# A change to a kernel

A Trainium2 kernel in Tile. Each change is traced through the code before it is run; then its result is given, and at the end why.

## The inputs

From the reference program:

~~~python
D_MODEL = 1024
BATCH = 1
SEQ = 512
DEPTH = 2
GRID_W = 64
CTX_LEN = 256
N_MOD = 9
FFN_HIDDEN = 2816
NORM_EPS = 1e-6
ROPE_THETA = 10000.0
Q_BLOCK = 128
DIFF_HEADS = 4
DIFF_HD = 64
MLA_HEADS = 4
MLA_Q_RANK = 256
MLA_KV_RANK = 128
MLA_NOPE = 128
MLA_ROPE = 64
MLA_V = 128
MLA_SCALE = (MLA_NOPE + MLA_ROPE) ** -0.5
SSD_HEADS = 16
SSD_HD = 64
SSD_INNER = SSD_HEADS * SSD_HD
SSD_GROUPS = 4
SSD_STATE = 128
SSD_CONV = 5
SSD_CHUNK = 128
NA_HEADS = 8
NA_HD = 64
NA_WIN_R = 8
NA_WIN_C = 16
DIFF_W = DIFF_HEADS * 2 * DIFF_HD
MLA_OUT = MLA_HEADS * MLA_V
AB_SIZES = (DIFF_W, DIFF_W, DIFF_W, MLA_Q_RANK, MLA_KV_RANK, MLA_ROPE)
IN_AB = DIFF_W * 3 + MLA_Q_RANK + MLA_KV_RANK + MLA_ROPE
MIX_AB = DIFF_W + MLA_OUT
SSD_CONV_CH = SSD_INNER + 2 * SSD_GROUPS * SSD_STATE
NA_W = NA_HEADS * NA_HD
CD_SIZES = (SSD_INNER, SSD_CONV_CH, 2 * SSD_HEADS, NA_W, NA_W, NA_W)
IN_CD = SSD_INNER + SSD_CONV_CH + 2 * SSD_HEADS + 3 * NA_W
MIX_CD = SSD_INNER + NA_W
~~~

The reference program's inputs, by name, type and shape:

~~~text
x: float32 [1, 512, 1024]
c: float32 [1, 1024]
ctx: float32 [1, 256, 1024]
c_ctx: float32 [1024]
w_mod: float32 [2, 1024, 9216]
b_mod: float32 [2, 9216]
g_ffn1: float32 [2, 1024]
w_ffn1_in: float32 [2, 1024, 5632]
w_ffn1_out: float32 [2, 2816, 1024]
g_mix: float32 [2, 1024]
g_ffn2: float32 [2, 1024]
w_ffn2_in: float32 [2, 1024, 5632]
w_ffn2_out: float32 [2, 2816, 1024]
ab_w_in: float32 [1, 1024, 1984]
ab_lam_q1: float32 [1, 64]
ab_lam_k1: float32 [1, 64]
ab_lam_q2: float32 [1, 64]
ab_lam_k2: float32 [1, 64]
ab_g_subln: float32 [1, 128]
ab_g_q: float32 [1, 256]
ab_w_uq: float32 [1, 256, 768]
ab_g_kv: float32 [1, 128]
ab_w_ukv: float32 [1, 128, 1024]
ab_w_out: float32 [1, 1024, 1024]
cd_w_in: float32 [1, 1024, 4640]
cd_conv_w: float32 [1, 5, 2048]
cd_conv_b: float32 [1, 2048]
cd_dt_bias: float32 [1, 2, 16]
cd_a_log: float32 [1, 2, 16]
cd_d_skip: float32 [1, 2, 16]
cd_g_norm: float32 [1, 1024]
cd_rpb: float32 [1, 8, 15, 31]
cd_w_out: float32 [1, 1536, 1024]
g_final: float32 [1024]
~~~

## The kernel

This version passes the check below. Parts that the changes do not touch are left out, as marked.

~~~python
import math
from contextlib import ExitStack, nullcontext
import numpy as np
import concourse.bass as bass
import concourse.tile as tile
from concourse import mybir
F32 = mybir.dt.float32
F32R = mybir.dt.float32r
BF16 = mybir.dt.bfloat16
AF = mybir.ActivationFunctionType
ALU = mybir.AluOpType
AX = mybir.AxisListType
P = 128
D = 1024
KD = D // P
NX = 512
NC = 256
T = NX + NC
# ... lines 19 to 21 left out
GRID_W = 64
SLOT = 776
NU = 38
STREAMS = ((0, 0, NX), (1, NX, NC))
FINE = ((0, 0, 256), (0, 256, 256), (1, NX, NC))
def fine(streams):
    return FINE if len(streams) == 2 else FINE[:2]
class Acc:
    def __init__(self, parts):
        self.parts = parts
    def at(self, m, c0, n):
        for (p0, ap) in self.parts:
            if p0 <= c0 and c0 + n <= p0 + ap.shape[-1]:
                return ap[:m, c0 - p0:c0 - p0 + n]
        raise AssertionError
    def pieces(self, total):
        out = []
        for (p0, ap) in self.parts:
            n = min(ap.shape[-1], total - p0)
            if n > 0:
                out.append((p0, n, ap[:, :n]))
        return out
# ... lines 44 to 47 left out
class Hybrid:
    def __init__(self, es, tc, a):
# ... lines 50 to 53 left out
        self.pwh = pool("wh", 4)
        self.pe = pool("e", 2)
        self.pu = pool("u", NU)
        self.psm = pool("sm", 6)
        self.pps = pool("ps", 2, space=bass.MemoryType.PSUM)
# ... lines 59 to 65 stand in the diff
    def u(self, n=T, dt=F32, name="u"):
        t = self.pu.tile([P, SLOT], dt, tag="u", name=name)
        return t[:, :n]
    def sm(self, n, name, bufs=None, dt=F32):
        k = {} if bufs is None else {"bufs": bufs}
        return self.psm.tile([P, n], dt, tag=f"sm_{name}", name=name, **k)
    def ps(self, name="ps"):
        return self.pps.tile([P, 1024], F32, tag="ps", name=name)
    def pb(self, name="pb"):
        return self.ppb.tile([P, 512], F32, tag="pb", name=name)
    def wraw(self, src):
        n = src.shape[-1]
        r = self.pwr.tile([P, 1024], F32, tag="wr", name="wraw")[:, :n]
        if self.held:
            self.held -= 1
            with self.tc.issue_after(self.gate.ins):
# ... lines 82 to 85 left out
    def wload(self, src, pool=False):
        nc = self.nc
        n = src.shape[-1]
        r = self.wraw(src)
        H = self.pwh.tile([P, 1024], F32R, tag="wH", name="wH")[:, :n]
        L = self.pwh.tile([P, 1024], F32R, tag="wL", name="wL")[:, :n]
        nc.scalar.copy(H, r)
        (nc.gpsimd if pool else nc.vector).tensor_tensor(L, r, H.bitcast(F32), ALU.subtract)
        return H, L
    def wfeed(self, srcs):
        self.wsrcs.extend(srcs)
    def wahead(self, n):
        while len(self.wq) < n and self.wsrcs:
            self.wq.append(self.wload(self.wsrcs.pop(0)))
    def wtake(self, n):
        self.wahead(n)
        out, self.wq = self.wq[:n], self.wq[n:]
        return out
    def mm3(self, out, l, r, start, stop):
        mm = self.nc.tensor.matmul
        mm(out, l[0], r[0], start=start, stop=False)
        mm(out, l[0], r[1], start=False, stop=False)
        mm(out, l[1], r[0], start=False, stop=stop)
    def acc2(self, name):
        return Acc([(0, self.ps(name))])
    def acc2b(self, name):
        return Acc([(0, self.pb(name)), (NX, self.pb(name))])
    def accs(self, n, name):
        return [self.acc2(name) if i < 2 else self.acc2b(name) for i in range(n)]
    def proj_k(self, blocks, streams, rhs, nk, ready):
        for k in range(nk):
            next(ready)
            for acc, (WH, WL), w0, wk, m in blocks:
                lo = w0 + wk * k
                for (s, c0, n) in streams:
                    self.mm3(acc.at(m, c0, n), (WH[:, lo:lo + m], WL[:, lo:lo + m]),
                             (rhs[0][k][:, c0:c0 + n], rhs[1][k][:, c0:c0 + n]), k == 0, k == nk - 1)
    def proj(self, blocks, streams, rhs, nk, ks=None):
        for (s, c0, n) in streams:
            for k in ks or range(nk):
                for acc, (WH, WL), w0, wk, m in blocks:
                    lo = w0 + wk * k
                    self.mm3(acc.at(m, c0, n), (WH[:, lo:lo + m], WL[:, lo:lo + m]),
                             (rhs[0][k][:, c0:c0 + n], rhs[1][k][:, c0:c0 + n]), k == 0, k == nk - 1)
    def split(self, src, H, L, pool=False):
        nc = self.nc
        nc.scalar.copy(H, src)
        (nc.gpsimd if pool else nc.vector).tensor_tensor(L, src, H.bitcast(F32), ALU.subtract)
    def evac_split(self, src, H, L, scale=None):
        nc = self.nc
        if scale is None:
# ... lines 137 to 140 left out
            nc.vector.scalar_tensor_tensor(L, src, scale, H.bitcast(F32), ALU.mult, ALU.subtract)
    def tick(self, n):
        self.due += n
        while self.due >= 1 and self.bg:
# ... lines 145 to 174 stand in the diff
                self.filler = None
                return
            self.credit -= c
    def load(self):
        nc, a = self.nc, self.a
        c = self.pc
        self.cst = c.tile([P, CONST_COLS], F32, name="cst")
        nc.scalar.dma_start(self.cst, a["consts"])
# ... lines 183 to 193 left out
        self.mod = [c.tile([P, 9, KD, 2], F32, name=f"mod{l}") for l in range(2)]
        self.gsc = c.tile([P, 6, KD, 2], F32, name="gsc")
        self.half = c.tile([P, 4, KD, 2], F32, name="half")
# ... lines 197 to 214 left out
    def silu_rows(self):
        nc, a = self.nc, self.a
        self.cb = []
        for s in range(2):
            row = []
            for h in range(2):
# ... lines 221 to 223 left out
                row.append(t)
            self.cb.append(row)
    def mod_load(self, dt):
        self.wmod[dt] = []
        for k0, nk in ((0, 3), (3, 3), (6, 2)):
            r = self.u(nk * 256, name="wmod")
            self.gate = self.nc.sync.dma_start(r, self.a["wmodA"][dt][:, k0 * 256:(k0 + nk) * 256])
            self.wmod[dt].append((k0, nk, r))
    def mod_first(self, dt):
        nc = self.nc
        acc = self.pb("modacc")
        for k0, nk, r in self.wmod.pop(dt):
            for i in range(nk):
# ... lines 237 to 241 left out
        cp = self.pb("modcol")
        for j in range(2):
            nc.tensor.matmul(cp[:, 2 * j:2 * j + 2], s[:, j * 128:(j + 1) * 128], self.sel, start=True, stop=True)
        for j in range(2):
            nc.vector.tensor_scalar(self.mod[0][:, j, dt], cp[:, 2 * j:2 * j + 2], self.bmod[:, 0, j, dt:dt + 1], None, ALU.add)
        self.gscale(0, 0, dt)
    def gscale(self, l, which, dt=None):
        sl = slice(0, KD) if dt is None else slice(dt, dt + 1)
# ... lines 250 to 252 left out
        self.nc.vector.scalar_tensor_tensor(
            self.gsc[:, gi, sl, :ns], self.mod[l][:, 3 * which + 1, sl, :ns], 1.0,
            self.gcol[:, gi, sl].unsqueeze(2).to_broadcast([P, n, ns]), ALU.add, ALU.mult)
    def half_scale(self, l, which):
        i = l * 2 + which
        ns = 1 if l == 1 and which == 1 else 2
        self.nc.vector.tensor_scalar(self.half[:, i, :, :ns], self.mod[l][:, 2 + 6 * which, :, :ns], 0.5, None, ALU.mult)
    def mod_block(self, l, j, dt, streams):
# ... lines 261 to 263 left out
        acc = self.sm(4, "modp", 4)
        for s in streams:
# ... lines 266 to 269 left out
        for s in streams:
            nc.vector.scalar_tensor_tensor(self.mod[l][:, j, dt, s:s + 1], acc[:, 2 * s:2 * s + 1],
                                           self.bmod[:, l, j, dt:dt + 1], acc[:, 2 * s + 1:2 * s + 2], ALU.add, ALU.add)
    def queue_mods(self, l, js):
        self.silu_rows()
        both = lambda j: l == 0 or j < 5
        for j in js:
            for dt in range(KD):
                self.bg.append(lambda l=l, j=j, dt=dt: self.mod_block(l, j, dt, (0, 1) if both(j) else (0,)))
            if j % 3 == 1:
                self.bg.append(lambda l=l, j=j: self.gscale(l, j // 3))
            elif j in (2, 8):
                self.bg.append(lambda l=l, j=j: self.half_scale(l, j // 6))
    def rstd(self, srcs, c0, n, count, eps):
        nc = self.nc
        nt = n // P
        ss = self.pb("ss")
# ... lines 287 to 297 left out
    def spread(self, r, n):
        bc = self.pb("bc") if n <= 512 else self.ps("bc")
# ... lines 300 to 303 left out
        self.acc = self.u(T, name="acc")
        self.sql = self.u(T, name="sql")
    def norm_add(self, k, c0, n):
# ... lines 307 to 310 left out
        elif k == KD - 1:
# ... lines 312 to 316 left out
    def norm_next(self, l, which, streams):
        self.nrm = (l, which, fine(streams))
# ... lines 319 to 321 left out
        s, c0, n = self.nrm[2][ci]
        self.stats[ci] = self.rstd((self.acc, self.sql), c0, n, D, EPS)
    def norm_apply(self, ci):
        nc = self.nc
        l, which, chunks = self.nrm
        s, c0, n = chunks[ci]
        bc = self.spread(self.stats.pop(ci), n)
        if l is None:
# ... lines 330 to 334 left out
        if ci == 0:
            self.hH = [self.u(T, F32R, "hH") for _ in range(KD)]
            self.hL = [self.u(T, F32R, "hL") for _ in range(KD)]
# ... lines 338 to 344 left out
        for k in range(KD):
            t, shift = ts.pop(k), self.mod[l][:, shift_j, k, s:s + 1]
            H, L = self.hH[k][:, c0:c0 + n], self.hL[k][:, c0:c0 + n]
# ... lines 348 to 351 left out
    def head(self, blocks):
# ... lines 353 to 355 left out
        for ci, ch in enumerate(chunks):
            if ci < last:
                self.proj(blocks, [ch], h, KD)
                if ci == 0:
                    self.norm_apply(last)
            else:
                self.proj(blocks, [ch], h, KD, range(0, 4))
                for b in blocks:
                    self.proj([b], [ch], h, KD, range(4, KD))
    def norm_first(self):
        nc = self.nc
        self.hH = [self.u(T, F32R, "hH") for _ in range(KD)]
        self.hL = [self.u(T, F32R, "hL") for _ in range(KD)]
        nc.vector.tensor_tensor(self.acc, self.acc, self.sql, ALU.add)
        bc = self.spread(self.rstd((self.acc,), 0, T, D, EPS), T)
        def scaled(k):
            t = self.u(T, name="nt")
            for (s, c0, n) in STREAMS:
# ... lines 374 to 376 left out
        def ready():
# ... lines 378 to 381 left out
            for k in range(KD):
                t = ts.pop(0)
                for (s, c0, n) in STREAMS:
# ... lines 385 to 391 left out
                for (s, c0, n) in STREAMS:
                    H = self.hH[k][:, c0:c0 + n]
# ... lines 394 to 397 left out
    def resid(self, acc, d, ch, scal, norm):
        s, c0, n = ch
        xs = self.x[:, d, c0:c0 + n]
        self.nc.vector.scalar_tensor_tensor(xs, acc.at(P, c0, n), scal[:, d, s:s + 1], xs, ALU.mult, ALU.add)
        if norm and n == 256 and d >= KD - 3:
            self.norm_add(d, c0, n)
    def out_proj(self, nk, rhs, streams, scal, norm):
        if norm:
            self.norm_begin()
        ntail = 3 if norm else 0
        tot = sum(st[2] for st in streams)
        for d in range(KD - ntail):
            w = self.wtake(1)[0]
            self.wahead(1)
            acc = self.acc2("po")
            for st in streams:
                self.proj([(acc, w, 0, P, P)], [st], rhs, nk)
                self.resid(acc, d, st, scal, False)
            self.tick(self.rate)
            if norm:
                self.norm_add(d, 0, tot)
        if norm:
            self.norm_next(*norm)
            self.tick(1000)
            tail = range(KD - ntail, KD)
            w = self.wtake(ntail)
            accs = self.accs(ntail, "po")
            chunks = fine(streams)
            for ci, ch in enumerate(chunks):
                for i, d in enumerate(tail):
                    if ci and i == ntail - 1:
                        self.norm_stat(ci - 1)
                    self.proj([(accs[i], w[i], 0, P, P)], [ch], rhs, nk)
                    self.resid(accs[i], d, ch, scal, True)
                if ci:
                    self.norm_apply(ci - 1)
            self.wahead(1)
            self.norm_stat(len(chunks) - 1)
    def ffn_feed(self, l, which):
        win, wout = self.a[f"win{l}{which}"], self.a[f"wout{l}{which}"]
        f0 = 0
        for nf in (8, 7, 7):
            self.wfeed([win[2 * f0 + j] for j in range(2 * nf)])
            self.wfeed([wout[d][:, f0 * P:(f0 + nf) * P] for d in range(KD)])
            f0 += nf
    def ffn(self, l, which, streams, rate, norm, feed, ready=None):
# ... lines 444 to 447 left out
        for gi, nf in enumerate((8, 7, 7)):
            gH, gL = [], []
            pend = {}
            order = [(f0 + j, half) for j in range(nf) for half in range(2)]
            i = 0
            while i < len(order):
                head = gi == 0 and i == 0
                take = order[i:i + (3 if head else 1)]
# ... lines 456 to 459 left out
                with self.tc.issue_after(self.mark.ins) if head and ready is not None else nullcontext():
                    blocks = [(acc, w, 0, P, P) for acc, w in zip(accs, self.wtake(len(take)))]
# ... lines 462 to 468 left out
                else:
                    self.proj(blocks, streams, (self.hH, self.hL), KD)
                if head:
                    self.wahead(1)
                    if ready is not None:
                        self.queue_mods(0, range(2, 9))
                for acc, (f, half) in zip(accs, take):
                    if half == 0:
# ... lines 477 to 479 left out
                    else:
# ... lines 481 to 483 left out
                        H, L = self.u(n, F32R, "gH"), self.u(n, F32R, "gL")
                        self.split(g, H, L, pool=True)
                        gH.append(H)
                        gL.append(L)
# ... lines 488 to 490 left out
            self.out_proj(nf, (gH, gL), streams, self.half[:, 2 * l + which], norm if gi == 2 else None)
            f0 += nf
    def rope(self, acc, dst, scale):
        nc = self.nc
        for (c0, n, ap) in acc.pieces(T):
            nc.scalar.activation(dst[:, c0:c0 + n], ap, AF.Copy, scale=scale)
        rot = self.u(NX, name="rot")
        nc.vector.stream_shuffle(rot, dst[:, :NX], mask=ROT)
        nc.vector.tensor_tensor(rot, rot, self.rsin, ALU.mult)
        nc.vector.tensor_tensor(dst[:, :NX], dst[:, :NX], self.rcos, ALU.mult)
        nc.vector.tensor_tensor(dst[:, :NX], dst[:, :NX], rot, ALU.add)
    def rope_split(self, src, scale, name, put):
# ... lines 503 to 505 left out
        H, L = self.u(T, F32R, name + "H"), self.u(T, F32R, name + "L")
        self.split(f, H, L)
# ... lines 508 to 523 left out
        for hd in range(4):
# ... lines 525 to 529 left out
    def key_chunks(self, qt):
        return ((0, NX), (NX, NC)) if qt < 4 else ((NX, NC),)
    def mixer_ab(self):
        nc, a = self.nc, self.a
        h = (self.hH, self.hL)
        rt = self.u(NX, name="rcos")
        nc.sync.dma_start(rt, a["rope"][:, 0])
        self.rcos = rt
        rt = self.u(NX, name="rsin")
# ... lines 539 to 552 left out
        def block(i):
            w = self.wtake(1)[0]
            self.wahead(1)
            p = self.acc2("pq")
            self.proj([(p, w, 0, P, P)], STREAMS, h, KD)
            return p
        qk = {}
        def head_block(hd, which, acc=None):
            put = lambda v: qk.__setitem__((hd, which), v)
            acc = block(2 * hd + which) if acc is None else acc
            yield from self.rope_split(acc, 1.0 if which else 0.125, "qk"[which], put)
        cat = [None] * 8
        nc.vector.tensor_scalar(small[:, 4:5], small[:, 0:1], 1.0 - LAMBDA_INIT, None, ALU.mult)
        def to_cat(o, gcol, idx):
            H, L = self.u(T, F32R, "catH"), self.u(T, F32R, "catL")
            for (_, c0, n) in STREAMS:
                pt = self.pb("pt")
# ... lines 570 to 572 left out
        def turned(p, n):
            at = self.u(n * P, name="at")
            for t0 in range(0, n, 4):
                m = min(4, n - t0)
                pt = self.pb("pt")
                self.transposes(p[:, t0 * P:], m, pt)
                nc.scalar.copy(at[:, t0 * P:(t0 + m) * P], pt[:, :m * P])
            return at
        def pv(at, kts, v, hd):
            po = self.pb("po")
            for i, kt in enumerate(kts):
                nc.tensor.matmul(po[:, :P], at[:, i * P:(i + 1) * P], v[hd][:, kt],
                                 start=i == 0, stop=i == len(kts) - 1)
            return po[:, :P]
        ods, sss = {}, {}
        def diff(hd, qt):
# ... lines 589 to 598 left out
            for c in range(2):
                sc = self.ps("sc")
                rows = slice(64 * c, 64 * c + 64)
                for (c0, w) in self.key_chunks(qt):
                    self.mm3(sc[:, c0 - off:c0 - off + w], (q[0][rows, qs], q[1][rows, qs]),
                             (k[0][rows, c0:c0 + w], k[1][rows, c0:c0 + w]), True, True)
                pr.append(self.softmax_parts(sc, n * P))
            (p0, r0, s0), (p1, r1, _) = pr
# ... lines 607 to 610 left out
            at = turned(p0, n)
            yield
            po = pv(at, kts, vd, hd)
            nc.vector.tensor_scalar(o[:, qs], po, r0, None, ALU.mult)
# ... lines 615 to 627 left out
        def mla(hd, qt):
# ... lines 629 to 638 left out
            for (c0, w) in self.key_chunks(qt):
                out = sc[:, c0 - off:c0 - off + w]
                self.mm3(out, (qn[0][:, qs], qn[1][:, qs]), (kn[0][:, c0:c0 + w], kn[1][:, c0:c0 + w]), True, False)
                self.mm3(out, (qr[0][rows, qs], qr[1][rows, qs]), (kr[0][rows, c0:c0 + w], kr[1][rows, c0:c0 + w]), False, True)
            p, r, _ = self.softmax_parts(sc, n * P)
            yield
            at = turned(p, n)
            yield
            po = pv(at, kts, lat["v"], hd)
            nc.vector.tensor_scalar(o[:, qs], po, r, None, ALU.mult)
# ... lines 649 to 651 left out
        half_w = lambda half: lambda d: a["wabo"][d][:, half * 512:(half + 1) * 512]
        half_rhs = lambda half: ([c[0] for c in cat[4 * half:4 * half + 4]], [c[1] for c in cat[4 * half:4 * half + 4]])
        self.wfeed([a["wabqk"][3]] + [a["wabv"][i] for i in range(4)] + [a["wabqk"][i] for i in range(4, 12)]
                   + [a["wuq"][0], a["wukv"], a["wuq"][1]])
        accs = self.accs(3, "pq")
        self.head([(acc, w, 0, P, P) for acc, w in zip(accs, self.wtake(3))])
        items = [head_block(i // 2, i % 2, acc) for i, acc in enumerate(accs)] + [head_block(1, 1)]
        vd = [self.u(T, name="vh").rearrange("p (t e) -> p t e", e=P) for _ in range(4)]
        def values():
            vp = [self.ps("vp") for _ in range(2)]
            vb = [vp[0][:, 0:512], vp[0][:, 512:1024], vp[1][:, 0:512], vp[1][:, 512:1024], self.pb("vp"), self.pb("vp")]
            for kp in range(4):
                w = self.wtake(1)[0]
                self.wahead(1)
                for kk in range(2):
                    k = 2 * kp + kk
                    for t in range(6):
                        self.mm3(vb[t],
                                 (h[0][k][:, t * P:(t + 1) * P], h[1][k][:, t * P:(t + 1) * P]),
                                 (w[0][:, kk * 512:(kk + 1) * 512], w[1][:, kk * 512:(kk + 1) * 512]),
                                 k == 0, k == KD - 1)
            for t in range(6):
                self.head_values(vb[t], t, vd)
            yield
# ... lines 676 to 686 stand in the diff
                items.append(mla(hd, qt))
        items.append(lambda: self.fill_some(1000.0))
        self.pipeline(items)
        self.wfeed([half_w(i)(d) for i in range(2) for d in range(KD)])
        self.ffn_feed(0, 1)
        self.out_proj(4, half_rhs(0), STREAMS, self.mod[0][:, 5], None)
# ... lines 693 to 698 stand in the diff
            done = 0.0
            for k in range(nk):
                lo = w0 + wk * k
                self.mm3(acc[:, :n], (w[0][:, lo:lo + P], w[1][:, lo:lo + P]),
                         (rhs[0][k][:, c0:c0 + n], rhs[1][k][:, c0:c0 + n]), k == 0, k == nk - 1)
                done += 3 * n / 2400.0
                if done >= quantum and k < nk - 1:
                    yield done
                    done = 0.0
            evac(c0, n, acc[:, :n])
            yield done
    def rope_x(self, dst):
        nc = self.nc
        rot = self.u(NX, name="rot")
        nc.vector.stream_shuffle(rot, dst[:, :NX], mask=ROT)
        nc.vector.tensor_tensor(rot, rot, self.rsin, ALU.mult)
        nc.vector.tensor_tensor(dst[:, :NX], dst[:, :NX], self.rcos, ALU.mult)
        nc.vector.tensor_tensor(dst[:, :NX], dst[:, :NX], rot, ALU.add)
    def ab_fill(self, h, qk, small, lat):
        nc = self.nc
        def take():
            w = self.wtake(1)[0]
            self.wahead(1)
            return w
        def projected(w, w0, nk, rhs, scale, rope, put, name):
# ... lines 724 to 728 left out
            yield from self.pieces(w, w0, P, nk, rhs, 1.2, evac)
            if name is None:
                put(f)
                return
            H, L = self.u(T, F32R, name + "H"), self.u(T, F32R, name + "L")
            self.split(f, H, L)
            put((H, L))
        for hd in (2, 3):
            for wh in range(2):
                yield from projected(take(), 0, KD, h, 1.0 if wh else 0.125, True,
                                     lambda v, key=(hd, wh): qk.__setitem__(key, v), "qk"[wh])
        raw = []
        for i in range(2):
            yield from projected(take(), 0, KD, h, 1.0, False, raw.append, None)
# ... lines 743 to 750 left out
        def scaled(r, fs, gs):
            for (_, c0, n) in STREAMS:
# ... lines 753 to 755 left out
        def parts(fs, key):
            lat[key] = ([], [])
            for f in fs:
                H, L = self.u(T, F32R, "latH"), self.u(T, F32R, "latL")
                self.split(f, H, L)
                lat[key][0].append(H)
                lat[key][1].append(L)
        acc = squares(raw[:2])
        yield from projected(take(), 0, KD, h, 1.0, False, raw.append, None)
        rq = self.rstd((acc,), 0, T, 256, EPS)
        acc = squares(raw[2:])
        kr = projected(take(), 0, KD, h, 1.0, True, lambda v: lat.__setitem__("kr", v), "kr")
        for i in range(2):
            yield next(kr)
        scaled(rq, raw[:2], (small[:, 1:2], small[:, 2:3]))
        for i in range(2):
            yield next(kr)
        parts(raw[:2], "cq")
        rk = self.rstd((acc,), 0, T, P, EPS)
        yield next(kr)
        scaled(rk, raw[2:], (small[:, 3:4],))
        yield from kr
# ... lines 778 to 780 left out
        lat.update(qn=[], kn=[], qr=[], v=[self.u(T, name="vh").rearrange("p (t e) -> p t e", e=P) for _ in range(4)])
        wq, wkv, ckv = take(), take(), lat["ckv"]
        for t in range(6):
            vp = self.pb("pvm")
            ts = slice(t * P, (t + 1) * P)
            self.mm3(vp, (ckv[0][0][:, ts], ckv[1][0][:, ts]), (wkv[0][:, 512:1024], wkv[1][:, 512:1024]), True, True)
            self.head_values(vp, t, lat["v"])
            yield 0.65
        def query(b):
            H, L = self.u(T, F32R, "qnH"), self.u(T, F32R, "qnL")
            yield from self.pieces(wq, b * 256, P, 2, lat["cq"], 1.2, evac_to(H, L, MLA_SCALE))
            lat["qn"].append((H, L))
        for hd in range(4):
            if hd == 2:
                wq = take()
            yield from query(2 * (hd % 2))
            if hd % 2 == 0:
                yield from projected(wq, 256, 2, lat["cq"], MLA_SCALE, True, lat["qr"].append, "qr")
            H, L = self.u(T, F32R, "knH"), self.u(T, F32R, "knL")
            yield from self.pieces(wkv, hd * P, P, 1, ckv, 1.2, evac_to(H, L, None))
            lat["kn"].append((H, L))
    def mixer_cd(self):
# ... lines 803 to 808 left out
        yspill = self.pd.tile([KD, P, NX], F32, name="yspill")
        vspill = self.pd.tile([T, 512], F32, name="vspill")
        csd = self.pd.tile([4, 2, 16, P], F32, name="csd")
        def conv(acc_, bi, n, name):
            xp = self.u(SLOT, name="xp")
            nc.gpsimd.memset(xp[:, 0:2], 0.0)
            nc.gpsimd.memset(xp[:, 514:516], 0.0)
            nc.scalar.copy(xp[:, 2:514], acc_.at(P, 0, NX))
            if n > NX:
                nc.gpsimd.memset(xp[:, 772:774], 0.0)
                nc.scalar.copy(xp[:, 516:772], acc_.at(P, NX, NC))
            w = 770 if n > NX else NX
            acc = self.u(w, name="cv")
# ... lines 822 to 827 stand in the diff
            return acc
        def tcol(t):
            return t * P if t < 4 else 514 + (t - 4) * P
        def tok_transposes(y, name):
            o = self.u(T, name=name)
            for t0, n in ((0, 4), (4, 2)):
                pt = self.pb("ptt")
                for t in range(n):
                    nc.tensor.transpose(pt[:, t * P:(t + 1) * P], y[:, tcol(t0 + t):tcol(t0 + t) + P], self.ident)
# ... lines 837 to 848 stand in the diff
                grp[g]["bT"], grp[g]["b"] = y, o
# ... lines 850 to 860 stand in the diff
            return [xbc_done(0, kind, acc) for kind, acc in zip(kinds, accs)]
# ... lines 862 to 868 stand in the diff
                        self.mm3(pz[:, t * 256:(t + 1) * 256],
# ... lines 870 to 881 stand in the diff
        tt = self.pc.tile([P, 192], F32, name="dtv")
        dtt = self.pc.tile([P, 192], F32, name="dtt")
        cs = self.pc.tile([P, 2, 6, 16], F32, name="cs")
        ecs = self.pc.tile([P, 2, 6, 16], F32, name="ecs")
        etot = self.pc.tile([P, 2, 6, 16], F32, name="etot")
        wst = self.pc.tile([P, 2, 6, 16], F32, name="wst")
# ... lines 888 to 897 stand in the diff
            pt = self.pb("pdtt")
            for t in range(6):
                nc.tensor.transpose(pt[:, t * 32:(t + 1) * 32], dtT[:32, t * P:(t + 1) * P], self.ident[:32, :32])
            nc.vector.tensor_tensor(as6(tt), as6(pt[:, :192]), bc6(rows[:, 0]), ALU.add)
# ... lines 902 to 926 left out
            pcs = self.pb("pcs")
# ... lines 928 to 941 left out
            pct = self.pb("pct")
# ... lines 943 to 952 left out
        xcols = [self.x[:, k, NX:T] for k in range(KD)]
# ... lines 954 to 956 left out
        def states(g):
            xws = []
            for dr in range(2):
                xw = []
                for b in range(2):
                    w_ = self.u(T, name="xw")
                    w3 = w_.rearrange("p (t h d) -> p t h d", h=2, d=64)
                    sc = wst[:, dr, :, 4 * g + 2 * b:4 * g + 2 * b + 2].unsqueeze(3).to_broadcast([P, 6, 2, 64])
                    nc.vector.tensor_tensor(w3, x4(g)[b], sc, ALU.mult)
                    xw.append(w_)
                xws.append(xw)
            yield
            yield
            prev = [None, None]
            for i in range(5):
                for dr in range(2):
                    t = seqs[dr][i]
                    pst = self.pb("pst")
                    for b in range(2):
                        nc.tensor.matmul(pst[:, b * P:(b + 1) * P], grp[g]["b"][:, t * P:(t + 1) * P], xws[dr][b][:, t * P:(t + 1) * P],
                                         start=True, stop=True)
                    if i == 0:
                        S = self.u(256, name="S")
                        nc.scalar.copy(S, pst[:, :256])
                    else:
                        S = xcols[4 * dr + ((i - 1) if dr == 0 else (4 - i))]
                        S3 = S.rearrange("p (h d) -> p h d", d=64)
                        nc.vector.tensor_tensor(S3, prev[dr].rearrange("p (h d) -> p h d", d=64),
                                                etot[:, dr, t, hs(g)].unsqueeze(2).to_broadcast([P, 4, 64]), ALU.mult)
                        nc.vector.tensor_tensor(S, S, pst[:, :256], ALU.add)
                    prev[dr] = S
        gs = {}
        def chunk(g, t):
            if t == 0:
                gs[g] = ([self.u(512, name="y") for _ in range(2)], self.sm(4, "gss", 2), self.u(256, name="gnorm"))
# ... lines 992 to 996 left out
            E = self.pe.tile([P, 1024], F32, tag="E", name="E")
# ... lines 998 to 1003 left out
            pg = self.pb("pg")
# ... lines 1005 to 1017 left out
            po, py = self.pb("po"), self.pb("py")
            for dr in range(2):
                nc.tensor.matmul(po[:, dr * 256:(dr + 1) * 256], cT[:, ts], xcols[4 * dr + t], start=True, stop=True)
# ... lines 1021 to 1023 left out
            nc.vector.tensor_tensor(yd[:, :512].rearrange("p (d h q) -> p d h q", d=2, h=4),
                                    po.rearrange("p (d h q) -> p d h q", d=2, h=4),
# ... lines 1026 to 1044 left out
            for b in range(2):
                pt = self.pb("pyt")
# ... lines 1047 to 1050 left out
                nc.scalar.copy(o, pt)
                nc.sync.dma_start(yspill[2 * g + b], o)
        vgrid = vspill[0:NX].rearrange("(r c w) d -> c r w d", r=8, w=8)
        nqk, nsp, vpc, orow, oT = {}, {}, {}, {}, [None] * 4
        def na_v(half):
# ... lines 1056 to 1062 stand in the diff
                        out = px[:, t * 256:(t + 1) * 256] if t < 4 else pc[:, (t - 4) * 256:(t - 3) * 256]
# ... lines 1064 to 1069 stand in the diff
                    nc.vector.tensor_copy(v, px[:, 512:1024])
                else:
# ... lines 1072 to 1078 stand in the diff
                v = self.u(T, name="vt")
                for i, cb in enumerate(grp3):
                    dst = v[:, i * 256:(i + 1) * 256]
                    if cb < 7:
                        for j in range(2):
                            nc.sync.dma_start(dst[64 * j:64 * j + 64], vgrid[cb + j][:, :, cols])
                    else:
                        nc.sync.dma_start(dst, vspill[NX + (cb - 8) * P:NX + (cb - 7) * P, cols])
                    vpc[(half, cb)] = dst
# ... lines 1088 to 1096 stand in the diff
                                 p[:, 0:NX].rearrange("p (r c w) -> p c r w", r=8, w=8), AF.Copy, scale=1.0 if i % 2 else 0.125)
# ... lines 1098 to 1104 stand in the diff
            H, L = self.u(n, F32R, "nH"), self.u(n, F32R, "nL")
            self.split(f, H, L)
            nsp[i] = (H, L)
            if i % 2:
                hp = i // 2
                nsp[("b", hp)] = [self.u(T, name="rpb") for _ in range(2)]
                for e_ in range(2):
                    nc.sync.dma_start(nsp[("b", hp)][e_], a["rpb"][2 * hp + e_])
            yield
# ... lines 1114 to 1116 left out
        def na_unit(hp, gq):
# ... lines 1118 to 1121 left out
            for e_ in range(2):
# ... lines 1123 to 1125 left out
                self.mm3(sc2[:, e_, 0:256], l, (k[0][rows_, ks], k[1][rows_, ks]), True, True)
                self.mm3(sc2[:, e_, 256:512], l, (k[0][rows_, NX:T], k[1][rows_, NX:T]), True, True)
# ... lines 1128 to 1132 left out
            for e_ in range(2):
                p = self.u(512, name="np")
                nc.scalar.activation(p, sc2[:, e_], AF.Exp, bias=nm[:, e_:e_ + 1], scale=1.0, accum_out=s[:, e_:e_ + 1])
                ps.append(p)
# ... lines 1137 to 1140 left out
            for e_ in range(2):
                pt = self.pb("npt")
                self.transposes(ps[e_], 4, pt)
                at = self.u(512, name="nat")
                if e_:
                    nc.vector.tensor_copy(at, pt)
                else:
                    nc.scalar.copy(at, pt)
                ats.append(at)
# ... lines 1150 to 1152 left out
            po = self.pb("npo")
            vk = [vpc[(hp // 2, cb)] for cb in vkeys[gq] + (8, 9)]
            for e_ in range(2):
                c0 = (hp % 2) * P + e_ * 64
                for i in range(4):
                    nc.tensor.matmul(po[:, e_ * 64:(e_ + 1) * 64], ats[e_][:, i * P:(i + 1) * P], vk[i][:, c0:c0 + 64],
                                     start=i == 0, stop=i == 3)
            nc.vector.tensor_tensor(orow[hp][:, qs].rearrange("p (e d) -> p e d", d=64), po[:, :P].rearrange("p (e d) -> p e d", d=64),
# ... lines 1161 to 1164 left out
            pto = self.pb("pto")
            self.transposes(orow[hp], 4, pto)
            H, L = self.u(NX, F32R, "oH"), self.u(NX, F32R, "oL")
            pp = pto.rearrange("p (c r w) -> p r c w", r=8, w=8)
            nat = lambda ap: ap.rearrange("p (r c w) -> p r c w", r=8, w=8)
# ... lines 1170 to 1207 stand in the diff
        self.out = out
        self.load()
        self.silu_c()
        self.load_x()
# ... lines 1212 to 1218 left out
        self.ffn_feed(0, 0)
        self.ffn(0, 0, STREAMS, 1.0, (0, 1, STREAMS), lambda: self.wfeed([a["wabqk"][i] for i in range(3)]), ready)
        self.mixer_ab()
        self.queue_mods(1, range(0, 5))
        self.ffn(0, 1, STREAMS, 0.7, (1, 0, STREAMS), lambda: self.ffn_feed(1, 0))
        self.queue_mods(1, range(5, 9))
        self.ffn(1, 0, STREAMS, 0.6, (1, 1, STREAMS), lambda: self.wfeed([a["wxbc"][i] for i in (8, 0, 1)]))
        self.mixer_cd()
        self.ffn(1, 1, STREAMS[:1], 0, (None, None, STREAMS[:1]), lambda: None)
# ... lines 1228 to 1239 left out
def _rope():
    t = np.arange(NX)
# ... lines 1242 to 1251 left out
def _rpb_index():
# ... lines 1253 to 1259 left out
    for g, b0 in ((0, 0), (1, 1), (3, 4)):
        qcol = (16 * g + ql)[:, None]
        kcol = (8 * b0 + kb * 8 + kc8)[None]
        lo = np.clip(qcol - 8, 0, GRID_W - 16)
        ok = (kcol >= lo) & (kcol < lo + 16)
        ins.append(ok)
        dcs.append(np.where(ok, kcol - qcol + 15, 31))
    dc = np.stack(dcs, 1)
    return np.broadcast_to(dr[:, None], dc.shape), dc
def _layout(i):
    f = lambda v: np.ascontiguousarray(v)
    i = {k: np.asarray(v) for k, v in i.items()}
# ... lines 1272 to 1308 left out
    o["wxbc"] = colblk(cd[:, 1024:3072])
    o["wz"] = f(cd[:, :1024].reshape(2, 4, P, 4, 256).transpose(3, 0, 2, 1, 4).reshape(4, 2, P, 1024))
    o["wdt"] = f(cd[:, 3072:3104].reshape(KD, P, 32).transpose(1, 0, 2).reshape(P, 256))
    nqk = cd[:, 3104:4128].reshape(D, 2, 4, P).transpose(0, 2, 1, 3).reshape(D, 1024)
    o["wnqk"] = colblk(nqk)
    o["wnv"] = f(cd[:, 4128:4640].reshape(2, 4, P, 2, 256).transpose(3, 0, 2, 1, 4).reshape(2, 2, P, 1024))
# ... lines 1315 to 1322 left out
    o["wcdo1"] = f(wo[:1024].reshape(8, P, KD, P).transpose(2, 1, 0, 3).reshape(KD, P, 1024))
    o["wcdo2"] = f(wo[1024:].reshape(4, P, KD, P).transpose(2, 1, 0, 3).reshape(KD, P, 512))
# ... lines 1325 to 1328 left out
def kernel(**inputs):
    import concourse.bacc as _bacc
    from concourse.bass_utils import run_bass_kernel_spmd as _run
# ... lines 1332 to 1334 left out
    for name, v in arrays.items():
        feed[f"in_{name}"] = v
        args[name] = nc.dram_tensor(f"in_{name}", v.shape, mybir.dt.from_np(v.dtype), kind="ExternalInput").ap()
    out = nc.dram_tensor("out_y", (P, KD, NX), F32, kind="ExternalOutput").ap()
# ... lines 1339 to 1342 left out
    return np.ascontiguousarray(y.transpose(2, 1, 0).reshape(1, NX, D))
~~~

## The check

Each version is built for the chip and then run in the instruction-level simulator with its race detector on. The run must end, and the outputs must be finite and agree with the reference within bounds. A version can fail by a data race, a semaphore race, a deadlock, NaN or inf, wrong values, a read of memory that it has not written, or a refusal by the build. The simulator fills memory that was never written with NaN and refuses most reads of bytes that still belong to an earlier tile. Tile gives a tile its slot at its first write; tiles of one tag take their slots in the order in which the code first writes them, while other ready work may be reordered; a deadlock over slots is found when the kernel is built.

## Change 1, to the kernel above

~~~diff
--- before.py
+++ after.py
@@ -59,7 +59,7 @@
         self.ppb = pool("pb", 4, space=bass.MemoryType.PSUM)
         self.pd = pool("dr", 1, space=bass.MemoryType.DRAM)
         self.wmod = {}
-        self.filler, self.credit, self.share = None, 0.0, 0.0
+        self.active, self.filler, self.credit, self.share = [], None, 0.0, 0.0
         self.wsrcs, self.wq = [], []
         self.held = 0
         self.bg, self.due, self.rate = [], 0.0, 0.0
@@ -145,30 +145,32 @@
             self.due -= 1
             self.bg.pop(0)()
         self.due = min(self.due, 1.0)
+    def spawn(self, gen):
+        if next(gen, self) is not self:
+            self.active.append(gen)
+    def step(self):
+        stages = list(reversed(self.active))
+        for g in stages:
+            if next(g, self) is self:
+                self.active.remove(g)
+            self.fill_some(self.share / len(stages))
     def pipeline(self, items):
-        active = []
-        def step():
-            for g in list(reversed(active)):
-                try:
-                    next(g)
-                except StopIteration:
-                    active.remove(g)
-                self.fill_some()
         for it in items:
             if callable(it):
                 it()
             else:
-                active.append(it)
-                step()
-        while active:
-            step()
+                if it is not None:
+                    self.active.append(it)
+                self.step()
+        while self.active:
+            self.step()
     def fill_until(self, cond):
         while not cond():
             self.credit -= next(self.filler, 0.0)
-    def fill_some(self, cost=None):
+    def fill_some(self, cost):
         if self.filler is None:
             return
-        self.credit += self.share if cost is None else cost
+        self.credit += cost
         while self.credit > 0:
             c = next(self.filler, None)
             if c is None:
@@ -676,11 +678,11 @@
         items.append(values())
         items.append(lambda: self.start_fill(self.ab_fill(h, qk, small, lat)))
         for hd in range(4):
-            items.append(lambda s=(0.75, 0.9, 0.9, 0.8)[hd]: setattr(self, "share", s))
+            items.append(lambda s=(2.5, 3.0, 3.0, 2.7)[hd]: self.set_share(s))
             items.append(lambda hd=hd: self.fill_until(lambda: (hd, 1) in qk))
             for qt in range(6):
                 items.append(diff(hd, qt))
-        items.append(lambda: setattr(self, "share", 0.25))
+        items.append(lambda: self.set_share(0.8))
         for hd in range(4):
             items.append(lambda hd=hd: self.fill_until(lambda: len(lat.get("kn", ())) > hd))
             for qt in range(6):
@@ -693,6 +695,22 @@
         self.out_proj(4, half_rhs(1), STREAMS, self.mod[0][:, 5], (0, 2, STREAMS))
     def start_fill(self, gen):
         self.filler, self.credit = gen, 0.0
+    def set_share(self, s):
+        self.share = s
+    def quanta(self, blocks, streams, rhs, nk, quantum):
+        done = 0.0
+        for (_, c0, n) in streams:
+            for k in range(nk):
+                for acc, (WH, WL), w0, wk, m in blocks:
+                    lo = w0 + wk * k
+                    self.mm3(acc.at(m, c0, n), (WH[:, lo:lo + m], WL[:, lo:lo + m]),
+                             (rhs[0][k][:, c0:c0 + n], rhs[1][k][:, c0:c0 + n]), k == 0, k == nk - 1)
+                    done += 3 * n / 2400.0
+                if done >= quantum:
+                    yield done
+                    done = 0.0
+        if done:
+            yield done
     def pieces(self, w, w0, wk, nk, rhs, quantum, evac):
         for (_, c0, n) in STREAMS:
             acc = self.pb("pf")
@@ -822,6 +840,7 @@
             nc.scalar.activation(acc, xp[:, 2:2 + w], AF.Identity, scale=convw[:, bi, 2:3], bias=convw[:, bi, 5:6])
             for tap in (0, 1, 3, 4):
                 nc.vector.scalar_tensor_tensor(acc, xp[:, tap:tap + w], convw[:, bi, tap:tap + 1], acc, ALU.mult, ALU.add)
+            yield
             th = self.u(w, name="th")
             nc.scalar.activation(th, acc, AF.Tanh)
             nc.vector.scalar_tensor_tensor(acc, th, 1.0, acc, ALU.add, ALU.mult)
@@ -837,12 +856,15 @@
                 nc.scalar.copy(o[:, t0 * P:(t0 + n) * P], pt[:, :n * P])
             return o
         grp = [{"x": [None, None]} for _ in range(4)]
+        def take():
+            w = self.wtake(1)[0]
+            self.wahead(1)
+            return w
         def xbc_done(g, kind, p):
-            y = conv(p, {"b": 8 + g, "x0": 2 * g, "x1": 2 * g + 1, "c": 12 + g}[kind], NX if kind == "c" else T, kind)
+            y = yield from conv(p, {"b": 8 + g, "x0": 2 * g, "x1": 2 * g + 1, "c": 12 + g}[kind], NX if kind == "c" else T, kind)
             if kind == "c":
                 grp[g]["cT"] = y
                 return
-            yield
             yield
             o = tok_transposes(y, "tok")
             if kind == "b":
@@ -850,11 +872,9 @@
             else:
                 grp[g]["x"][int(kind[1])] = o
         def xbc(g, kind):
-            bi = {"b": 8 + g, "x0": 2 * g, "x1": 2 * g + 1, "c": 12 + g}[kind]
-            w = self.wload(a["wxbc"][bi])
             p = self.acc2("pxbc")
-            self.proj([(p, w, 0, P, P)], STREAMS[:1] if kind == "c" else STREAMS, h, KD)
-            yield from xbc_done(g, kind, p)
+            yield from self.quanta([(p, take(), 0, P, P)], STREAMS[:1] if kind == "c" else STREAMS, h, KD, 1.2)
+            self.spawn(xbc_done(g, kind, p))
         def xbc_first(kinds):
             accs = self.accs(3, "pxbc")
             self.head([(acc, w, 0, P, P) for acc, w in zip(accs, self.wtake(3))])
@@ -862,7 +882,7 @@
         def gate(g):
             pz = self.ps("pz")
             for hf in range(2):
-                w = self.wload(a["wz"][g, hf])
+                w = take()
                 for kk in range(4):
                     k = hf * 4 + kk
                     for t in range(4):
@@ -870,12 +890,12 @@
                                  (h[0][k][:, t * P:(t + 1) * P], h[1][k][:, t * P:(t + 1) * P]),
                                  (w[0][:, kk * 256:(kk + 1) * 256], w[1][:, kk * 256:(kk + 1) * 256]),
                                  k == 0 and t % 2 == 0, k == KD - 1 and t % 2 == 1)
+                    yield 1.3
             grp[g]["z"] = [self.u(512, name="z") for _ in range(2)]
             for i in range(2):
                 zi = grp[g]["z"][i]
                 nc.scalar.activation(zi, pz[:, i * 512:(i + 1) * 512], AF.Tanh, scale=0.5)
                 nc.vector.scalar_tensor_tensor(zi, zi, 1.0, pz[:, i * 512:(i + 1) * 512], ALU.add, ALU.mult)
-            yield
         as6 = lambda ap: ap.rearrange("p (t c) -> p t c", c=32)
         bc6 = lambda r: r.unsqueeze(1).to_broadcast([P, 6, 32])
         flat = lambda t: t.rearrange("p a b c -> p (a b c)")
@@ -888,10 +908,11 @@
         ldt = self.pc.tile([P, 192], F32, name="ldt")
         ldd = ldt.rearrange("p (t d c) -> p d t c", d=2, c=16)
         dtd = dtt.rearrange("p (t d c) -> p d t c", d=2, c=16)
-        def steps():
-            w = self.wload(a["wdt"])
+        def dt_proj():
             p = self.acc2("pdt")
-            self.proj([(p, w, 0, 32, 32)], STREAMS, h, KD)
+            yield from self.quanta([(p, take(), 0, 32, 32)], STREAMS, h, KD, 1.2)
+            self.spawn(steps(p))
+        def steps(p):
             dtT = self.u(T, name="dtT")
             nc.scalar.copy(dtT[:32], p.at(32, 0, T))
             yield
@@ -1056,7 +1077,7 @@
             px = self.ps("pvx")
             pc = self.pb("pvc")
             for hf in range(2):
-                w = self.wload(a["wnv"][half, hf])
+                w = take()
                 for kk in range(4):
                     k = hf * 4 + kk
                     for t in range(6):
@@ -1064,6 +1085,7 @@
                         self.mm3(out, (h[0][k][:, t * P:(t + 1) * P], h[1][k][:, t * P:(t + 1) * P]),
                                  (w[0][:, kk * 256:(kk + 1) * 256], w[1][:, kk * 256:(kk + 1) * 256]),
                                  k == 0 and t % 2 == 0, k == KD - 1 and t % 2 == 1)
+                    yield 1.92
             for j in range(3):
                 v = self.u(512, name="vn")
                 if j % 2:
@@ -1072,7 +1094,6 @@
                     nc.scalar.copy(v, pc if j else px[:, 0:512])
                 dst = vspill[j * 256:(j + 1) * 256, half * 256:(half + 1) * 256].rearrange("(t p) d -> p t d", p=P)
                 nc.sync.dma_start(dst, v.rearrange("p (t d) -> p t d", t=2))
-            yield
         def na_load(half):
             cols = slice(half * 256, (half + 1) * 256)
             for grp3 in ((0, 2, 1), (3, 5, 4), (6, 8, 9)):
@@ -1088,9 +1109,8 @@
             yield
         def na_proj(i):
             n = T if i % 2 else NX
-            w = self.wload(a["wnqk"][i])
             acc = self.acc2("pn")
-            self.proj([(acc, w, 0, P, P)], STREAMS if n > NX else STREAMS[:1], h, KD)
+            yield from self.quanta([(acc, take(), 0, P, P)], STREAMS if n > NX else STREAMS[:1], h, KD, 1.2)
             p = acc.parts[0][1]
             f = self.u(n, name="nf")
             nc.scalar.activation(f[:, 0:NX].rearrange("p (c r w) -> p c r w", c=8, w=8),
@@ -1098,7 +1118,6 @@
             if n > NX:
                 nc.scalar.copy(f[:, NX:T], p[:, NX:T])
             nqk[i] = f
-            yield
         def na_split(i):
             f = nqk.pop(i)
             n = T if i % 2 else NX
@@ -1170,38 +1189,67 @@
             nc.scalar.copy(nat(H), pp)
             nc.vector.tensor_tensor(nat(L), pp, nat(H).bitcast(F32), ALU.subtract)
             oT[hp] = (H, L)
-        items = xbc_first(("b", "x0", "x1")) + [steps(), xbc(0, "c"), gate(0), xbc(1, "b"), xbc(1, "x0")]
-        fill = {0: [xbc(1, "x1"), xbc(1, "c"), gate(1), na_v(0), xbc(2, "b"), xbc(2, "x0")],
-                1: [xbc(2, "x1"), xbc(2, "c"), gate(2), na_v(1), xbc(3, "b"), xbc(3, "x0")],
-                2: [xbc(3, "x1"), xbc(3, "c"), gate(3), na_proj(0), na_proj(1), na_proj(2)],
-                3: [na_proj(i) for i in range(3, 8)]}
+        def project_out():
+            for half in range(2):
+                ys = []
+                for b in range(4 * half, 4 * half + 4):
+                    f = self.u(NX, name="yld")
+                    nc.sync.dma_start(f, yspill[b])
+                    H, L = self.u(NX, F32R, "yH"), self.u(NX, F32R, "yL")
+                    self.split(f, H, L)
+                    ys.append((H, L))
+                yield 0.0
+                for d in range(KD):
+                    acc = Acc([(0, self.pb("po"))])
+                    yield from self.quanta([(acc, take(), 0, P, P)], STREAMS[:1], hl(ys), 4, 1.2)
+                    self.resid(acc, d, STREAMS[0], self.mod[1][:, 5], False)
+        hl = lambda v: ([c[0] for c in v], [c[1] for c in v])
+        kinds = ("b", "x0", "x1", "c")
+        order = [("dt",), ("c", 0), ("z", 0)]
+        for g in range(1, 4):
+            order += [(kind, g) for kind in kinds] + [("z", g)] + ([("v", g - 1)] if g < 3 else [])
+        order += [("n", i) for i in range(8)]
+        for o in order:
+            kind, g = o[0], o[-1]
+            if kind == "dt":
+                self.wfeed([a["wdt"]])
+            elif kind == "z":
+                self.wfeed([a["wz"][g, hf] for hf in range(2)])
+            elif kind == "v":
+                self.wfeed([a["wnv"][g, hf] for hf in range(2)])
+            elif kind == "n":
+                self.wfeed([a["wnqk"][g]])
+            else:
+                self.wfeed([a["wxbc"][{"b": 8 + g, "x0": 2 * g, "x1": 2 * g + 1, "c": 12 + g}[kind]]])
+        self.wfeed([a["wcdo1"][d][:, half * 512:(half + 1) * 512] for half in range(2) for d in range(KD)])
+        self.wfeed([a["wcdo2"][d] for d in range(KD)])
+        self.ffn_feed(1, 1)
+        reached = []
+        def projections():
+            for o in order:
+                kind, g = o[0], o[-1]
+                gen = {"dt": dt_proj, "z": lambda: gate(g), "v": lambda: na_v(g), "n": lambda: na_proj(g)}.get(kind, lambda: xbc(g, kind))
+                yield from gen()
+                reached.append(o)
+            yield from project_out()
+        def upto(o):
+            return lambda: self.fill_until(lambda: o in reached)
+        items = [lambda: self.set_share(6.0)] + xbc_first(("b", "x0", "x1"))
+        items.insert(1, lambda: self.start_fill(projections()))
+        items += [None] * 5
+        budget = (11.0, 11.0, 9.0, 8.0)
         for g in range(4):
-            f = fill[g]
-            items.append(states(g))
-            n = (len(f) + 3) // 4
+            items += [lambda g=g: self.set_share(budget[g]), upto(("z", g)), None, None, states(g)]
             for t in range(4):
-                items.extend(f[:n])
-                f = f[n:]
                 items.append(chunk(g, t))
-            items.extend(f)
-        items += [na_load(0), na_split(0), na_split(1), na_load(1)]
+        items += [lambda: self.set_share(3.0), upto(("n", 7)), na_load(0), na_split(0), na_split(1), na_load(1)]
         for hp in range(4):
             for gq in range(4):
                 items.append(na_unit(hp, gq))
                 if hp < 3 and gq in (1, 2):
                     items.append(na_split(2 * hp + 1 + gq))
+        items.append(lambda: self.fill_some(1000.0))
         self.pipeline(items)
-        ysT = []
-        for b in range(KD):
-            f = self.u(NX, name="yld")
-            nc.sync.dma_start(f, yspill[b])
-            H, L = self.u(NX, F32R, "yH"), self.u(NX, F32R, "yL")
-            self.split(f, H, L)
-            ysT.append((H, L))
-        hl = lambda v: ([c[0] for c in v], [c[1] for c in v])
-        self.wfeed([a["wcdo1"][d] for d in range(KD)] + [a["wcdo2"][d] for d in range(KD)])
-        self.ffn_feed(1, 1)
-        self.out_proj(8, hl(ysT), STREAMS[:1], self.mod[1][:, 5], None)
         self.out_proj(4, hl(oT), STREAMS[:1], self.mod[1][:, 5], (1, 2, STREAMS[:1]))
     def run(self, out):
         a = self.a
~~~

### Trace

1. The diff in order.
 - `__init__`, `spawn`, `step`, `pipeline`, `fill_some`: stages move to `self.active`. Each step hands `self.share` in total to the filler, split over the stages.
 - `mixer_ab`: shares are rescaled.
 - `quanta`: `mm3` loops that yield their cost.
 - `conv` becomes a generator. `xbc`, `gate`, `dt_proj`, `na_v` and `na_proj` take weights from the queue (tags `wr`, `wH`, `wL`) and hold a `ps` or `pb` accumulator over yields.
 - `project_out` reads `yspill` (DRAM) and updates `x[:, d, 0:512]`.
 - The item list: one filler `projections()` paced by `budget`, and `out_proj(8, ...)` removed. Tag `u` (38 slots) is touched throughout.

2. Weight queue: does each take get its own block? The earlier feed holds `wxbc` 8, 0, 1, and `xbc_first` takes those three. The new feed then gives `wdt` (1), c0 (1), z0 (2), and per group b, x0, x1, c, two `wz`, and two `wnv` for g below 3. After those come eight `wnqk`, sixteen halves of `wcdo1`, `wcdo2`, and the FFN. `projections()` takes in that order, with two takes in `gate` and in `na_v`. The half slice `half * 512` holds blocks 4·half to 4·half+3, which matches `ys`. The weights line up.

3. Accumulators: can three `ps` tiles be live early on? `accs(3)` gives two `ps` tiles and a `pb` pair. The first `xbc_done` copies its accumulator into `xp` before `fill_some` starts `dt_proj`, so the live ones are acc 1 and `pdt`, which is two. `spawn` runs the copies at once, so a projection's accumulator is drained when it ends. This closes for the opening steps. For `chunk`, lines 992 to 996 and 998 to 1003 are left out.

4. `spawn` inside `step`: `stages` is a copy, so appending is safe. A spawned `xbc_done` has next 1 (conv taps) at spawn, next 2 (tanh), and next 3 (`tok_transposes`). After `upto(("z", g))` the two `None` steps give x1 its nexts 2 and 3, so `x4(g)` exists when `states(g)` starts. Names are defined in time, `hl` included.

5. `steps(p)`: is `wst` written before `states(0)`? `dt` ends in the second step and is spawned there. The third through tenth steps give it eight more nexts before `states(0)`, against five before its first next in the old list. That closes.

6. Filler costs.
 - `quanta` charges 3·512/2400 = 0.64 per `mm3` over 512 columns and 0.32 over 256.
 - `dt`, b, x0 and x1 cost 7.68 each, and c costs 5.12. `gate` costs 8·1.3 = 10.4 and `na_v` 8·1.92 = 15.36. The eight `na_proj` cost 51.2 together.
 - Cumulative ends: z0 23.2, z1 61.76, v0 77.12, z2 115.68, v1 131.04.
 - Group 3: b3 138.72, x0 146.4, x1 154.08, c3 159.2, z3 169.6. Then n7 is at 220.8, and the second half of `project_out` starts at 241.28.

7. Pace. Eight steps at 6.0 reach about 48. Two `None` steps at 11 reach 70. `states(0)` and four chunks reach 125. Group 1 follows: `None` 136, `None` 147, `states(1)` 158, `chunk(1,0)` 169. `upto` only forces a minimum; no line holds the filler back to a maximum. Seven steps at 11 spend 77 against 53.92 of work per group, so the filler runs ever further ahead.

8. How many `u` slots does that need? Count tiles with an accessor still to come when c3 is spawned, during the step that adds `chunk(1,0)`:
 - `hH` and `hL`: 16, still read by gate(3) and every `na_proj`.
 - Group 1: `bT`, `b`, two x, `cT`, two `z`, which is 7. `b` is still to be read by the states loop.
 - Group 2: all 7, since z2 ended at 115.68.
 - `states(1)`: four `xw`. Its next 1 wrote them, next 2 only passes a yield, and the matmuls that read them come in next 3, one step later.
 - That is 34. Group 3 adds `bT`, the x0 tile and the x1 conv tile: 37.
 - The conv of c3 then needs `xp` and `cv`: 39.
 `NU = 38`.

9. Could an earlier release rescue it? The `xw` tiles of `dr` 1 are freed only after all ten state iterations, those of `dr` 0 after nine. Their first copies need new `u` tiles, `S = self.u(256, name="S")`, and first writes within a tag keep code order, so `S` stands behind c3's tiles. `pst` has four `pb` slots, so the matmuls cannot all run without those copies. Group 1 tiles are freed by chunks that read the states. Group 2 tiles wait on chunks later still. The 16 h tiles wait on projections behind c3, whose outputs need `u` tiles as well. Nothing ahead in tag order frees another slot.

10. Does the count rest on the exact pace? The hidden yields of `steps` could leave a `None` step with no active stage, lowering the position by some tens. The surplus still grows in group 1 and group 2. There the 16 h tiles, two or three groups of 7, the `xw` or `y` tiles and the `nf` tiles coexist. With groups 2 and 3 complete during group 2's chunks: 16 + 14 + 4 `xw` = 34, plus one `nf` for each finished `na_proj`. The fifth passes 38 if `xw` is still held, and afterwards `y`, `gnorm` and the `nf` tiles take its place.

11. `yspill`: is it written before `project_out` reads it? Half 1 starts at 241.28. Group 2 runs from 202 to 265, so `nc.sync.dma_start(f, yspill[b])` for b = 6 and 7 is issued before `chunk(3,3)` has stored them. No `upto` guards this. Even with the stalls of step 10, group 3's budget of 56 passes 241 before its last chunk. The second fault is a read of DRAM never written, which would bring NaN.

12. Chunk against states: `chunk(g,0)` now directly follows `states(g)`, so its second next precedes the states loop. Whether `po` reads `xcols` there depends on yields in lines 1005 to 1017, which are left out.

13. Weighing: the `yspill` fault would appear only when the program runs. The slot shortage is met while the kernel is being built, with 39 tiles wanted and 38 slots at c3 in group 1. The forecast is a deadlock over slots of tag `u`, with the unwritten `yspill` read behind it.

Verdict before the run: it deadlocks (chance of passing: 4 in 100).

### Result

The version deadlocked.

~~~text
DeadlockException: Deadlock detected!
Tile E_20131 (needed by I-20132, InstDMACopy from kernel.py::1020) is waiting for a slot of tag 'E' (without tag= or offset=, a tile's tag is its name) of pool 'e' (bufs=2); all of that tag's slots are held by E_19847, E_19947.
Tile gm_19954 (needed by I-19955, InstTensorTensor from kernel.py::1028) is waiting for a slot of tag 'u' of pool 'u' (bufs=38); all of that tag's slots are held by cv_18872, cv_19003, cv_19294, cv_19489, cv_19886, gnorm_19844, hH_18406, hH_18407, hH_18408, hH_18409, hH_18410, hH_18411, hH_18412, hH_18413, hL_18414, hL_18415, hL_18416, hL_18417, hL_18418, hL_18419, hL_18420, hL_18421, tok_19063, tok_19180, tok_19210, tok_19428, tok_19526, tok_19668, xw_19739, xw_19741, xw_19743, xw_19745, yd_19849, yd_19949, z_19191, z_19192, z_19618, z_19619.
Tile pxbc_20056 (needed by I-20063, InstMatmult from kernel.py::106) is waiting for a slot of tag 'ps' of pool 'ps' (bufs=2); all of that tag's slots are held by pxbc_19892, pxbc_19968.
Tile wH_20333 (needed by I-20335, InstTensorCopy from kernel.py::92) is waiting for a slot of tag 'wH' (without tag= or offset=, a tile's tag is its name) of pool 'wh' (bufs=4); all of that tag's slots are held by wH_19971, wH_20059, wH_20162, wH_20248.
Tile pst_20084 (needed by I-20085, InstMatmult from kernel.py::997) is waiting for a slot of tag 'pb' of pool 'pb' (bufs=4); all of that tag's slots are held by pg_19952, pst_20069, pst_20074, pst_20079.
Tile wraw_20667 (needed by I-20668, InstDMACopy from kernel.py::84) is waiting for a slot of tag 'wr' of pool 'wr' (bufs=3); all of that tag's slots are held by wraw_20331, wraw_20466, wraw_20586.
If the tiles on a line above must be live at the same time, raise bufs= for their tag or give some of them another tag.
  line 1387, in kernel: with tile.TileContext(nc) as tc:
~~~

## Trying a fix

Step 8 names tag `u` but places it a group late. Held are `hH`/`hL` 16, two complete groups 14 (`z_19191` to `z_19619`), `xw` 4, `gnorm_19844`, two `yd`, and `cv_19886`: 38, so `gm_19954` waits in group 0. `budget` let `projections()` finish group 1 and enter group 2 before the `states(0)` matmuls, where `pst_20084` waits. A second wait: `E_20131` is written before the older chunk's later next, which likely last reads `E_19847`, because `items.append(chunk(g, t))` now follows itself without a step between and `step` runs the newest stage first. The repair proposed is a ceiling on finished projections and spaced chunks. Raising `NU` would leave the lead unbounded. The same missing ceiling covers step 11: `project_out` must wait for `yspill`.

~~~diff
--- before.py
+++ after.py
@@ -61,4 +61,5 @@
         self.wmod = {}
         self.active, self.filler, self.credit, self.share = [], None, 0.0, 0.0
+        self.reached, self.cap = [], math.inf
         self.wsrcs, self.wq = [], []
         self.held = 0
@@ -173,4 +174,7 @@
         self.credit += cost
         while self.credit > 0:
+            if len(self.reached) >= self.cap:
+                self.credit = 0.0
+                return
             c = next(self.filler, None)
             if c is None:
@@ -696,6 +700,6 @@
     def start_fill(self, gen):
         self.filler, self.credit = gen, 0.0
-    def set_share(self, s):
-        self.share = s
+    def set_share(self, s, cap=math.inf):
+        self.share, self.cap = s, cap
     def quanta(self, blocks, streams, rhs, nk, quantum):
         done = 0.0
@@ -1225,5 +1229,5 @@
         self.wfeed([a["wcdo2"][d] for d in range(KD)])
         self.ffn_feed(1, 1)
-        reached = []
+        reached = self.reached
         def projections():
             for o in order:
@@ -1232,18 +1236,22 @@
                 yield from gen()
                 reached.append(o)
+                yield 0.0
             yield from project_out()
         def upto(o):
             return lambda: self.fill_until(lambda: o in reached)
-        items = [lambda: self.set_share(6.0)] + xbc_first(("b", "x0", "x1"))
+        items = [lambda: self.set_share(6.0, 5)] + xbc_first(("b", "x0", "x1"))
         items.insert(1, lambda: self.start_fill(projections()))
         items += [None] * 5
-        budget = (11.0, 11.0, 9.0, 8.0)
+        budget = (5.5, 5.5, 4.5, 4.0)
+        caps = ((5, 7, 9), (11, 13, 15), (17, 19, 21), (21, 23, 26))
         for g in range(4):
-            items += [lambda g=g: self.set_share(budget[g]), upto(("z", g)), None, None, states(g)]
+            items += [lambda g=g: self.set_share(budget[g], caps[g][0]), upto(("z", g)), None, None, states(g), None, None]
             for t in range(4):
-                items.append(chunk(g, t))
-        items += [lambda: self.set_share(3.0), upto(("n", 7)), na_load(0), na_split(0), na_split(1), na_load(1)]
+                items += [lambda g=g, t=t: self.set_share(budget[g], caps[g][min(t + 1, 2)]), chunk(g, t), None]
+        items += [lambda: self.set_share(3.0, len(order)), upto(("n", 7)), na_load(0), na_split(0), na_split(1), na_load(1)]
         for hp in range(4):
             for gq in range(4):
+                if hp == 3 and gq == 0:
+                    items.append(lambda: self.set_share(3.0))
                 items.append(na_unit(hp, gq))
                 if hp < 3 and gq in (1, 2):
~~~

The caps keep the filler no further ahead than the old item list, and the steps after `states(g)` run its loop before `chunk(g, 0)`. One step between chunks leaves at most two `E` tiles live. `project_out` starts only at hp 3, after every `yspill` store. The estimated peak of tag `u` is 36 to 37 of 38, so an unseen temporary in a left-out line could still overflow; PSUM tiles held across yields are the other risk. Passing is likelier than not. Chance of passing: 72 in 100.

The patched version passed the check.

The run confirms the patch as a whole, in the simulator and not on a chip. The patch cures the slot shortage with two measures at once: the ceiling gives up some filler lead, and the `None` steps after `states(g)` put the states loop ahead of `chunk(g, 0)`. The run does not show that a repair needs both a ceiling and spaced chunks. That the older chunk's later next last reads `E_19847` is a guess at left-out lines. Chunks 2 and 3 were adjacent before too. `z_19191` to `z_19619` names only four of the 14 tiles. At hp 3 the uncapped filler passes "the old item list".

## Why change 1 failed

The deciding rule comes from the check's terms: tiles of one tag get their slots in the order in which the code first writes them. The states loop stands behind the newer chunk, so its first `S` is queued behind that chunk's `gm`. The `pst` tiles wait for the `S` copies, and the `xw` tiles stay live for the loop. Before the change, fixed `fill` lists bounded how much projection work preceded each chunk, and their first two items after `states(g)` gave it the steps that put its loop ahead of `chunk(g, 0)`.

On a chip. The build stops while the instructions are being ordered, so no program exists and nothing reaches a chip.

The trace in hindsight. The forecast was right. Step 7 decided it: "no line holds the filler back to a maximum".

Step 8 put the stall too late, at c3 during `chunk(1,0)`, with "That is 34" and then 39. The build stopped at the second chunk of group 0. Step 7's own pace gives 92 when that chunk begins, past z1 at 61.76 and b2 at 84.8. Step 8 never counted group 0's chunks, and it left out the chunks' own tiles such as `yd`, `gnorm` and `gm`.

Step 9's "`S` stands behind c3's tiles" has the right mechanism at a place the build never reached. Step 13's "at c3 in group 1" repeats the error.

Step 10 guessed at pace, and step 12 rested on left-out lines. The `yspill` fault of step 11 was never met in a run, because the build stopped first; the patched version holds `project_out` back with its cap.

To carry over. When a background filler replaces fixed interleaving, find what bounds how far ahead it can run. Then count the shared tag's live tiles from the first group's chunks on, including the chunk's own scratch tiles and the order in which the states' tiles are first written.
